# A change to a kernel

A Trainium2 kernel in raw Bass. Each change is traced through the code before it is run; then its result is given, and at the end why.

## The inputs

From the reference program:

~~~python
D_MODEL = 1024
BATCH = 1
SEQ = 1024
DEPTH = 1
MIX_WIDTH = D_MODEL
GLA_HEADS = 4
GLA_WIDTH = MIX_WIDTH // 2
GLA_DV = GLA_WIDTH // GLA_HEADS
GLA_DK = GLA_DV // 2
GLA_RANK = 16
GLA_TAU = 16.0
HG_HEADS = 4
HG_WIDTH = MIX_WIDTH - GLA_WIDTH
HG_DK = HG_WIDTH // HG_HEADS
HG_DV = HG_DK
CHUNK = 64
IN_SIZES = (GLA_HEADS * GLA_DK, GLA_HEADS * GLA_DK, GLA_WIDTH, GLA_WIDTH, GLA_RANK,
            HG_WIDTH, HG_WIDTH, HG_WIDTH, HG_WIDTH)
IN_COLS = GLA_HEADS * GLA_DK * 2 + GLA_WIDTH * 2 + GLA_RANK + HG_WIDTH * 4
N_GROUPS = 4
EXPERTS_PER_GROUP = 8
N_EXPERTS = N_GROUPS * EXPERTS_PER_GROUP
EXPERT_FF = D_MODEL // 4
TOP_K = 2
EPS = 1e-6
kernel_name = "hymba_gla_hgrn2_hmoe_adaln"
_drawn_inputs = setup_inputs
def setup_inputs(seed: int = 0) -> dict:
    key = jax.random.key(seed)
    ks = jax.random.split(key, 24)
    f32 = jnp.float32
    def nrm(k, shape, fan_in, mult=1.0):
        return jax.random.normal(k, shape, f32) * (mult * fan_in ** -0.5)
    L, D = DEPTH, D_MODEL
    return {
        "x": jax.random.normal(ks[0], (BATCH, SEQ, D), f32),
        "c": jax.random.normal(ks[1], (BATCH, D), f32),
        "w_ada": nrm(ks[2], (L, D, 6 * D), D, 0.5),
        "b_ada": 0.02 * jax.random.normal(ks[3], (L, 6 * D), f32),
        "norm1_g": 1.0 + 0.02 * jax.random.normal(ks[4], (L, D), f32),
        "w_in": nrm(ks[5], (L, D, IN_COLS), D),
        "gla_w_a2": nrm(ks[6], (L, GLA_RANK, GLA_HEADS * GLA_DK), GLA_RANK),
        "gla_b_a": 0.1 * jax.random.normal(ks[7], (L, GLA_HEADS * GLA_DK), f32),
        "gla_norm_g": 1.0 + 0.02 * jax.random.normal(ks[8], (L, GLA_DV), f32),
        "hg_norm_g": 1.0 + 0.02 * jax.random.normal(ks[9], (L, HG_DV), f32),
        "hg_lb_logits": 0.1 * jax.random.normal(ks[10], (L + 1, HG_WIDTH), f32),
        "w_out": nrm(ks[11], (L, MIX_WIDTH, D), MIX_WIDTH),
        "norm2_g": 1.0 + 0.02 * jax.random.normal(ks[12], (L, D), f32),
        "w_rg": nrm(ks[13], (L, D, N_GROUPS), D),
        "b_rg": 0.01 * jax.random.normal(ks[14], (L, N_GROUPS), f32),
        "w_re": nrm(ks[15], (L, D, N_EXPERTS), D),
        "b_re": 0.01 * jax.random.normal(ks[16], (L, N_EXPERTS), f32),
        "w_exp_gate": nrm(ks[17], (L, N_EXPERTS, D, EXPERT_FF), D),
        "w_exp_up": nrm(ks[18], (L, N_EXPERTS, D, EXPERT_FF), D),
        "w_exp_down": nrm(ks[19], (L, N_EXPERTS, EXPERT_FF, D), EXPERT_FF),
        "w_ada_final": nrm(ks[20], (D, 2 * D), D, 0.5),
        "b_ada_final": 0.02 * jax.random.normal(ks[21], (2 * D,), f32),
        "norm_f_g": 1.0 + 0.02 * jax.random.normal(ks[22], (D,), f32),
    }
def setup_inputs(seed=0):
    import zlib
    import numpy as np
    out = dict(_drawn_inputs(seed))
    spreads = {}
    factors = {'norm1_g': 5.477,
     'gla_b_a': 5.729,
     'gla_norm_g': 8.0,
     'hg_norm_g': 8.0,
     'hg_lb_logits': 4.004,
     'norm2_g': 5.421,
     'b_rg': 8.0,
     'b_re': 8.0,
     'norm_f_g': 8.839,
     'b_ada_final': 2.698}
    for name, (base, spread) in spreads.items():
        noise = np.random.default_rng([zlib.crc32(name.encode()), seed]).standard_normal(out[name].shape)
        drawn = base * np.exp(spread * noise) if base else spread * noise
        out[name] = __import__('jax').numpy.asarray(drawn.astype(out[name].dtype))
    for name, factor in factors.items():
        out[name] = (out[name] * factor).astype(out[name].dtype)
    return out
~~~

## The kernel

This version passes the check below. Parts that the changes do not touch are left out, as marked.

~~~python
from contextlib import ExitStack
import concourse.bass as bass
from concourse import mybir
F32 = mybir.dt.float32
F32R = mybir.dt.float32r
BF16 = mybir.dt.bfloat16
I32 = mybir.dt.int32
U32 = mybir.dt.uint32
U8 = mybir.dt.uint8
ALU = mybir.AluOpType
ACT = mybir.ActivationFunctionType
AX = mybir.AxisListType.X
P = 128
EPS = 1e-6
C = 96
# ... lines 16 to 21 left out
def layer_kernel(nc, x, c, w_ada, b_ada, norm1_g, w_in, gla_w_a2, gla_b_a, gla_norm_g, hg_norm_g,
                 hg_lb_logits, w_out, norm2_g, w_rg, b_rg, w_re, b_re, w_exp_gate, w_exp_up,
                 w_exp_down, w_ada_final, b_ada_final, norm_f_g, out):
    T, D = x.shape[1], x.shape[2]
    NT = T // P
    KD = D // P
    HALF = 512
    NE, FF = w_exp_gate.shape[1], w_exp_gate.shape[3]
    NG = w_rg.shape[2]
# ... lines 31 to 33 left out
    NX = (2 * T) // C
    MX = (T - 1) // C
    NSLOT = (NE + NX) * C
    PLANE = 2 * T
    PAD = 7 * T
# ... lines 39 to 69 left out
    jobs = []
# ... lines 71 to 97 left out
        return UNIT_ADA[u + 1] if u + 1 < UNITS else None
    def row_jobs(v):
        return [("row", v, 0), ("row", v, 1)] if v else []
# ... lines 101 to 108 stand in the diff
    jobs += [(0,) + j for j in gv_jobs(0)] + row_jobs(UNIT_ADA[0])
    for u in range(UNITS):
        if u + 1 < UNITS:
            jobs += [(u + 1,) + j for j in ahead_jobs(u + 1)]
        jobs += [("khT", u, 0), ("khT", u, 1)]
        gates = [(u,) + j for j in gate_jobs(u)]
        before_row = ROW_STEP.get(u, 0) // 4 if is_gla(u) else 0
        jobs += gates[:before_row] + row_jobs(unit_row(u)) + gates[before_row:]
        if u + 1 < UNITS:
            jobs += [(u + 1,) + j for j in woven_jobs(u + 1)]
# ... lines 119 to 125 stand in the diff
    for u in range(UNITS):
        for t in range(NT):
            for h in range(heads(u)):
# ... lines 129 to 132 left out
    with ExitStack() as ctx:
        def at(name, kb, shape, dt=F32):
            return nc.alloc_sbuf_tensor_at(name, shape, dt, offset=BASE + int(kb * KB))
        def sem(name):
            return ctx.enter_context(nc.semaphore(name))
# ... lines 138 to 185 left out
        IDENT = at("IDENT", 196, [P, P])
# ... lines 187 to 222 left out
        TICK = small("TICK", [P, 1])
# ... lines 224 to 231 left out
        XG = at("XG", 104, [P, 4, D])
# ... lines 233 to 248 left out
        EM = rtmp("EM", [P, NT, NE])
        SCR = rtmp("SCR", [P, NT, NE])
        OHG = rtmp("OHG", [P, NT, NG])
        GD = rtmp("GD", [P, NT, NG])
        PEN = rtmp("PEN", [P, NT, NG])
        V8 = rtmp("V8", [P, 10, NT])
        assert rt[0] <= 196
        rt[0] = 196.5
        M1 = rtmp("M1", [P, NT, NE])
        M2 = rtmp("M2", [P, NT, NE])
        MB = rtmp("MB", [P, NT * NE], BF16, 2)
        RK = rtmp("RK", [P, NT, NE])
        CNT = rtmp("CNT", [P, NE])
        NXE = rtmp("NXE", [P, NE])
# ... lines 263 to 277 stand in the diff
        IDX = at("IDX", 200.5, [C, NE + NX], U32)
        IDXC = at("IDXC", 200.75, [C, 4], U32)
        IDXS = at("IDXS", 200.78125, [C, 2], U32)
        XE = at("XE", 200.8125, [1, NX], I32)
        NXI = at("NXI", 200.9375, [1, 1], I32)
        ZT = at("ZT", 133, [C, NE + NX], U32)
# ... lines 284 to 287 left out
        PS = ctx.enter_context(nc.psum_tensor("PS", [P, 8 * HALF], F32))
        PJ = [PS[:, i * HALF:(i + 1) * HALF] for i in range(2)]
# ... lines 290 to 294 left out
        XB = [PS[:, b * HALF:(b + 1) * HALF] for b in X_BANK]
        COL = [PS[:, b * HALF:b * HALF + KD] for b in (7, 0)]
        SQ = PS[:, 2 * HALF:4 * HALF]
# ... lines 298 to 303 stand in the diff
        YS = [TP, YP[0].rearrange("p (b n) -> p b n", b=2), YP[1].rearrange("p (b n) -> p b n", b=2)]
        SUM_ON_PE = 4
        def halves(ap):
            return ap.rearrange("p (b n) -> p b n", b=2)
        xn_d = nc.dram_tensor("xn_rows", [T, D], F32, kind="Internal").ap()
        tab_d = nc.dram_tensor("slot_tokens", [NSLOT, 1], U32, kind="Internal").ap()
        ot_d = nc.dram_tensor("head_outputs", [7, P, T], F32, kind="Internal").ap()
        ada_d = nc.dram_tensor("ada_rows", [6, D], F32, kind="Internal").ap()
        gain_d = nc.dram_tensor("ada_gains", [4, D], F32, kind="Internal").ap()
# ... lines 313 to 322 left out
        rows_in = sem("rows_in")
# ... lines 324 to 341 left out
        wo_free = sem("wo_free")
        ios = sem("iotas")
        consts = sem("consts")
        pj_ready = sem("pj_ready")
        pj_free = [sem("pj_free0"), sem("pj_free1")]
# ... lines 347 to 374 left out
        r2 = sem("r2")
        xn_ready = sem("xn_ready")
        wrt_in = sem("wrt_in")
# ... lines 378 to 392 stand in the diff
        att_mul = sem("att_mul")
        atth_ready = sem("atth_ready")
        xg_in = [sem(f"xg_in{s}") for s in range(4)]
        idxc = sem("idxc")
# ... lines 397 to 412 left out
        idxg_ready = sem("idxg_ready")
# ... lines 414 to 434 left out
        def _(sp):
            def load_x(g):
                sp.dma_start(XR[:, 2 * g:2 * g + 2, :], x_rows[:, 2 * g:2 * g + 2, :]).then_inc(x_in[g], 16)
            def load_early(v):
                for k in range(KD):
                    n = EARLY.index(v) * KD + k
                    if n >= 8:
                        sp.wait_ge(ast_used, n - 7)
                    sp.dma_start(AST[:, n % 8, :], ada_slice(v, k)).then_inc(slab_in[n % 8], 16)
            def load_chunk(n):
                slot, col = chunk_slot[n], chunk_col[n]
                sp.dma_start(WF[:, slot, :, :], win[:, :, col:col + P]).then_inc(w_raw[slot], 16)
# ... lines 447 to 463 left out
            for n in range(WSLOTS, len(chunk_col)):
                before = max(m for m in range(n) if chunk_slot[m] == chunk_slot[n])
                sp.wait_ge(pj_ready, last_use[before] + 1)
                load_chunk(n)
            sp.wait_ge(pj_ready, number[(UNITS - 1,) + gv_jobs(UNITS - 1)[-1]] + 1)
            def load_wo(v):
                sp.dma_start(WOR[:, v, :], wo_rows[:, v, :]).then_inc(slab_in[v], 16)
            load_wo(0)
            load_wo(1)
            for i in range(3):
                sp.wait_ge(ot_st[i], 16 * ((14 - i + 2) // 3))
            sp.wait_ge(e_mul, ITEMS * UNITS)
            for v in range(8):
                if v < 7:
                    sp.dma_start(OTR[v][:], ot_d[v]).then_inc(slab_in[v], 16)
                if v + 2 < 8:
                    load_wo(v + 2)
            sp.wait_ge(o_ready, len(steps))
            for t in range(NT):
                sp.dma_start(X1[:, t, :], x_rows[:, t, :]).then_inc(x_in[t // 2], 16)
            def load_gate_up(e, s, done):
                sp.dma_start(WGU[s][:, 0], w_exp_gate[0, bass.ds(e, 1)].rearrange("a (p k) f -> p (a k) f", k=KD)).then_inc(done, 16)
                sp.dma_start(WGU[s][:, 1], w_exp_up[0, bass.ds(e, 1)].rearrange("a (p k) f -> p (a k) f", k=KD)).then_inc(done, 16)
            def load_down(e, s, done):
                sp.dma_start(WDN[s][:, :, :], w_exp_down[0, bass.ds(e, 1)].rearrange("a (j p) n -> p (a j) n", p=P)).then_inc(done, 16)
# ... lines 489 to 491 left out
            for t in range(NT - 1):
                sp.wait_ge(xn_ready, t + 1)
                sp.dma_start(xn_d[t * P:(t + 1) * P, :], XN[:, t % 2, :]).then_inc(xn_st[t % 2], 16)
# ... lines 495 to 503 stand in the diff
                    load_gate_up(4 * it + s, s, wexp_in[s])
                    sp.wait_ge(y_ready, 4 * it + (s - 3))
                    load_down(4 * it + s, s, wdn_in[s])
            sp.wait_ge(y_ready, NE)
            sp.wait_ge(nx_ready, 1)
            nx = sp.value_load(NXI[:, :], min_val=0, max_val=NX)
            with sp.If(nx > 0):
                sp.sem_inc(x_go, 1)
                with sp.Fori(0, NX) as i:
                    with sp.If(nx > i):
                        sp.wait_ge(x_go, i + 1)
# ... lines 515 to 517 left out
            for s in range(2):
                sp.wait_ge(y_st[s], 16 * NE // 2)
            sp.wait_ge(extras_done, 1)
            ys_rows = ys_d.rearrange("(k t p) d -> p k t d", p=P, t=NT)
            for t in range(NT):
                sp.dma_start(YG[t][:, :, :], ys_rows[:, 0:3:2, t, :]).then_inc(yg_in[t], 16)
            for t in range(NT):
                sp.wait_ge(out_ready, t + 1)
                sp.dma_start(out_rows[:, t, :], OUTT[:, t % 4, :]).then_inc(out_st[t % 4], 16)
            for s in range(4):
                sp.wait_ge(out_st[s], 16 * NT // 4)
        @block.gpsimd
        def _(pool):
            nc.gpsimd.memset(IDENT[:], 0.0).then_inc(ios, 1)
            nc.gpsimd.memset(ONESF[:], 1.0).then_inc(ios, 1)
            nc.gpsimd.memset(ZT[:], PAD).then_inc(zt_ready, 1)
            pool.iota(IOI[:], [[1, P]], base=0, channel_multiplier=0).then_inc(ios, 1)
            pool.iota(IOJ[:], [[0, P]], base=0, channel_multiplier=1).then_inc(ios, 1)
            pool.wait_ge(ios, 4)
            nc.gpsimd.affine_select(out=IDENT[:], in_=IDENT[:], compare_op=ALU.not_equal, fill=1.0, base=0,
                                    pattern=[[-1, P]], channel_multiplier=1).then_inc(ios, 1)
            pool.wait_ge(zt_ready, 1)
            pool.dma_start(tab_d.rearrange("(p n) a -> p (n a)", p=C), ZT[:]).then_inc(table_zero, 16)
# ... lines 541 to 563 left out
            pool.dma_start(GT1B[:], gain_d[0:1, :].to_broadcast([P, D])).then_inc(gt1_in, 16)
            pool.wait_ge(ot_st[2], 16 * 4)
            pool.dma_start(BR[:, 0:NG], b_rg.to_broadcast([P, NG])).then_inc(br_in, 16)
            pool.dma_start(BR[:, NG:], b_re.to_broadcast([P, NE])).then_inc(br_in, 16)
            pool.iota(TID[:], [[PLANE, 2], [P, NT]], base=0, channel_multiplier=1).then_inc(ios, 1)
            pool.iota(PR[:], [[-1, NE]], base=NE, channel_multiplier=0,
                      allow_small_or_imprecise_dtypes=True).then_inc(ios, 1)
            pool.iota(EC[:], [[C, NE]], base=0, channel_multiplier=0,
                      allow_small_or_imprecise_dtypes=True).then_inc(ios, 1)
# ... lines 573 to 615 stand in the diff
                nc.gpsimd.tensor_copy(IDXS[:, par:par + 1], IDX[:, bass.ds(n, 1)]).then_inc(idxs, 1)
                pool.wait_ge(idxs, n + 1)
                nc.gpsimd.tensor_tensor(TICK[:], IDENT[:, 0:1], IDENT[:, 0:1], ALU.add)
                pool.indirect_dma_start(
                    out=ys_d, out_offset=bass.IndirectOffsetOnAxis(ap=IDXS[:, par:par + 1], axis=0),
                    in_=YB[0:C, par, :], in_offset=None,
                    bounds_check=PLANE + T - 1, oob_is_err=False).then_inc(y_st[par], 16)
# ... lines 623 to 629 left out
                for s in range(4):
                    scatter(4 * it + (s - 7), (s + 1) % 2)
                    gather(it, s, False)
# ... lines 633 to 639 stand in the diff
                        nc.gpsimd.tensor_copy(IDXC[:, 0:1], IDXG[:, bass.ds(i + NE, 1)]).then_inc(xidx, 1)
                        pool.wait_ge(xidx, i + 1)
                        nc.gpsimd.tensor_tensor(TICK[:], IDENT[:, 0:1], IDENT[:, 0:1], ALU.add)
                        pool.indirect_dma_start(
                            out=XG[0:C, 0, :], out_offset=None, in_=xn_d,
                            in_offset=bass.IndirectOffsetOnAxis(ap=IDXC[:, 0:1], axis=0),
                            bounds_check=T - 1, oob_is_err=False).then_inc(xxg_in, 16)
                        pool.wait_ge(xyev, i + 1)
                        nc.gpsimd.tensor_copy(IDXS[:, 0:1], IDX[:, bass.ds(i + NE, 1)]).then_inc(xidxs, 1)
                        pool.wait_ge(xidxs, i + 1)
                        nc.gpsimd.tensor_tensor(TICK[:], IDENT[:, 0:1], IDENT[:, 0:1], ALU.add)
                        pool.indirect_dma_start(
                            out=ys_d, out_offset=bass.IndirectOffsetOnAxis(ap=IDXS[:, 0:1], axis=0),
                            in_=YB[0:C, 0, :], in_offset=None,
                            bounds_check=PLANE + T - 1, oob_is_err=False).then_inc(x_done, 16)
# ... lines 655 to 659 left out
        def _(act):
# ... lines 661 to 683 left out
            act.wait_ge(table_zero, 16)
            def high(u, name):
                n = chunk_at[(u, name)]
                slot = chunk_slot[n]
                act.wait_ge(w_raw[slot], 16 * chunk_slot[0:n + 1].count(slot))
                A(WH[:, slot], WF[:, slot], ACT.Copy).then_inc(wh_ready, 1)
# ... lines 690 to 719 left out
            def k_evac(u, name, half):
# ... lines 721 to 725 left out
                if name == "q":
                    dk = P // heads(u)
                    A(Q[:, u % 2, hs], src, ACT.Copy, scale=float(dk) ** -0.5).then_inc(f, 1)
# ... lines 729 to 744 left out
            def log_gate(u):
# ... lines 746 to 748 left out
                else:
                    h = u - GLA_UNITS
                    for half in range(2):
                        n = number[(u, "f", half)]
                        act.wait_ge(pj_free[n % 2], n // 2 + 1)
# ... lines 754 to 822 left out
            for u in range(UNITS):
# ... lines 824 to 868 left out
                if is_gla(u):
                    for _, i in gate_jobs(u):
                        n = number[(u, "gv", i)]
                        act.wait_ge(pj_free[n % 2], n // 2 + 1)
# ... lines 873 to 899 left out
                for h in range(nh):
                    vb = 2 * u + h if is_gla(u) else 4 + u - GLA_UNITS
                    for g in range(2):
# ... lines 903 to 905 left out
                        if u == UNITS - 1:
                            A(OTH[:, vb, g * HALF:(g + 1) * HALF], PJ[number[job] % 2], ACT.Copy, scale=gain).then_inc(oth7_ready, 1)
# ... lines 908 to 911 left out
                        A(OTS[i % 3][:], PJ[number[job] % 2], ACT.Copy, scale=gain).then_inc(f, 1)
# ... lines 913 to 917 left out
            def route_exps(g):
                hs = slice(g * NT // 2, (g + 1) * NT // 2)
                act.wait_ge(gd_ready, 2 * g + 1)
                A(GD[:, hs], GD[:, hs], ACT.Exp).then_inc(eg_ready, 1)
                act.wait_ge(gd_ready, 2 * g + 2)
                A(V8[:, 4, hs], V8[:, 3, hs], ACT.Exp).then_inc(eg_ready, 1)
# ... lines 924 to 938 left out
            act.dma_start(xn_d[(NT - 1) * P:NT * P, :], XN[:, (NT - 1) % 2, :]).then_inc(xn_st[(NT - 1) % 2], 16)
            for g in range(2):
                route_exps(g)
# ... lines 942 to 947 stand in the diff
                n = 4 * it + s
                act.wait_ge(wdn_in[s], 16 * it + 16)
                if not (first and s < 2):
# ... lines 951 to 953 left out
                if not (first and s < 2):
                    act.wait_ge(att_ready, 4 * it + (s - 1))
                A(SIL[:, s % 2], GU[s % 2][:, 0:FB * C].rearrange("p (j c) -> p j c", j=FB), ACT.Silu).then_inc(sil_ready, 1)
# ... lines 957 to 968 left out
            nx = act.value_load(NXI[:, :], min_val=0, max_val=NX)
            with act.If(nx > 0):
                with act.Fori(0, NX) as i:
                    with act.If(nx > i):
                        act.wait_ge(xgu, i + 1)
                        A(SIL[:, 0], GU[0][:, 0:FB * C].rearrange("p (j c) -> p j c", j=FB), ACT.Silu).then_inc(xsil, 1)
# ... lines 975 to 986 left out
        def _(v_):
            V = nc.vector
            cnt = [0]
            def link(ins):
                cnt[0] += 1
                ins.then_inc(dve, 1)
                v_.wait_ge(dve, cnt[0])
# ... lines 994 to 1017 left out
            def column(v, dst, gcol=None):
                v_.wait_ge(col_ready, EARLY.index(v) + 1)
# ... lines 1020 to 1046 left out
            def masks():
                v_.wait_ge(ios, 5)
# ... lines 1049 to 1060 left out
            def low(u, name):
                n = chunk_at[(u, name)]
                slot = chunk_slot[n]
                v_.wait_ge(wh_ready, n + 1)
                V.tensor_tensor(WL[:, slot], WF[:, slot], WH[:, slot].bitcast(F32), ALU.subtract).then_inc(wl_ready, 1)
# ... lines 1066 to 1068 left out
            def x_low(g):
                hs = slice(g * HALF, (g + 1) * HALF)
                for k in range(KD):
                    i = g * KD + k
                    v_.wait_ge(xh_ready, i + 1)
                    V.scalar_tensor_tensor(out=HFULL[:, k, hs], in0=XB[i], scalar=GS1[:, k:k + 1],
                                           in1=HT[:, k, hs].bitcast(F32), op0=ALU.mult,
                                           op1=ALU.subtract).then_inc(xt_done, 1)
# ... lines 1077 to 1135 left out
            def decay_steps(u):
# ... lines 1137 to 1150 left out
                first = [add, clamp] if is_gla(u) else [arrived]
# ... lines 1152 to 1271 left out
            def residual(t, half):
                hs = slice(half * HALF, (half + 1) * HALF)
                v_.wait_ge(wo_ready, 2 * t + half + 1)
                V.tensor_tensor(XTMP[:, hs], wo_bank(t, half), GT1B[:, hs], ALU.mult).then_inc(wo_free, 1)
                v_.wait_ge(wo_free, 2 * t + half + 1)
# ... lines 1277 to 1281 left out
            def x1_evac(t):
                if t >= 2:
                    v_.wait_ge(pj_ready, number[("lg", t - 2)] + 1)
                for half in range(2):
                    n = number[("x1T", t, half)]
                    v_.wait_ge(pj_ready, n + 1)
                    V.tensor_copy(X1T[:, t % 2, 4 * half:4 * half + 4, :],
                                  PJ[n % 2].rearrange("p (k n) -> p k n", k=4)).then_inc(pj_free[n % 2], 1)
                    v_.wait_ge(pj_free[n % 2], n // 2 + 1)
# ... lines 1291 to 1302 left out
            TH = NT // 2
            def bc_t(ap, w, n=TH):
                return ap.rearrange("p (a w) -> p a w", a=1).to_broadcast([P, n, w])
            def bc_w(ap, w):
                return ap.rearrange("p (t a) -> p t a", a=1).to_broadcast([P, TH, w])
            def bc_g(ap):
                return ap.rearrange("p t (g a) -> p (t g) a", a=1).to_broadcast([P, TH * NG, EG])
            def logits_evac(t):
# ... lines 1311 to 1313 left out
                V.scalar_tensor_tensor(out=LG[:, t, :], in0=PJ[n % 2][:, 0:W], scalar=RR[:, t:t + 1], in1=BR[:],
                                       op0=ALU.mult, op1=ALU.add).then_inc(pj_free[n % 2], 1)
                v_.wait_ge(pj_free[n % 2], n // 2 + 1)
            def router_rows():
                n = number[("rb", 0)]
                v_.wait_ge(pj_ready, n + 1)
                V.tensor_tensor(BR[:], BR[:], PJ[n % 2][:, 0:W], ALU.add).then_inc(pj_free[n % 2], 1)
                v_.wait_ge(pj_free[n % 2], n // 2 + 1)
                link(V.tensor_tensor(WRT[:], WRT[:], GS2[:].rearrange("p (k a) -> p k a", a=1).to_broadcast([P, KD, W]),
                                     ALU.mult))
            def choose(g):
# ... lines 1325 to 1340 left out
                def pick(mx, oh):
                    link(V.tensor_reduce(mx, em, AX, ALU.max))
                    link(V.tensor_tensor(scr, em, bc_w(mx, NE), ALU.is_ge))
                    link(V.tensor_tensor(scr, scr, bc_t(PR[:], NE), ALU.mult))
                    link(V.tensor_reduce(vq, scr, AX, ALU.max))
                    link(V.tensor_tensor(oh, scr, bc_w(vq, NE), ALU.is_equal))
                pick(v1, M1[:, hs])
                link(V.scalar_tensor_tensor(out=em, in0=M1[:, hs], scalar=-3.0 * BIG, in1=em, op0=ALU.mult, op1=ALU.add))
                pick(v2, M2[:, hs])
                V.tensor_tensor(MB[:, g * TH * NE:(g + 1) * TH * NE].rearrange("p (t e) -> p t e", t=TH),
# ... lines 1351 to 1364 stand in the diff
                    link(V.tensor_reduce(V8[:, 7, hs], EM[:, hs], AX, ALU.add))
                    last = V.tensor_copy(dst[:, k, hs], V8[:, 7, hs])
# ... lines 1367 to 1380 stand in the diff
            later_column(UNITS - 1)
            for t in range(1, 3):
                for half in range(2):
# ... lines 1384 to 1402 left out
            choose(0)
            residual(5, 1)
            x1_evac(4)
# ... lines 1406 to 1413 stand in the diff
            residual(7, 0)
            logits_evac(5)
            x1_evac(6)
            residual(7, 1)
            logits_evac(6)
            x1_evac(7)
# ... lines 1420 to 1459 stand in the diff
                    ks = slice(4 * b, 4 * b + 4)
                    i = V.tensor_tensor(dst, TP[:, b, 0:4 * C].rearrange("p (k n) -> p k n", k=4),
                                        GS2[:, ks].rearrange("p (k a) -> p k a", a=1).to_broadcast([P, 4, C]), ALU.mult)
                i.then_inc(scaled, 1)
                v_.wait_ge(scaled, count)
                for b in range(2):
                    dst = XGT[:, slot, 4 * b:4 * b + 4, :]
                    ks = slice(4 * b, 4 * b + 4)
                    i = V.tensor_tensor(dst, dst, SH2[:, ks].rearrange("p (k a) -> p k a", a=1).to_broadcast([P, 4, C]),
                                        ALU.add)
                i.then_inc(done, 1)
            def act_mul(par, done):
                V.tensor_tensor(ATT[:, par], SIL[:, par],
                                GU[par][:, FB * C:2 * FB * C].rearrange("p (j c) -> p j c", j=FB), ALU.mult).then_inc(done, 1)
            def y_evac(par, done):
                V.tensor_tensor(YB[0:C, par, 0:HALF], YP[par][0:C, 0:HALF], GT2B[0:C, 0:HALF], ALU.mult)
                V.tensor_tensor(YB[0:C, par, HALF:D], YP[par][0:C, HALF:D], GT2B[0:C, HALF:D], ALU.mult).then_inc(done, 1)
            def expert_step(it, s, first, last):
# ... lines 1478 to 1490 left out
                V.tensor_tensor(ATTL[:, s % 2], ATT[:, s % 2], ATTH[:, s % 2].bitcast(F32), ALU.subtract).then_inc(att_ready, 1)
                if not (first and s == 0):
                    par = (s + 1) % 2
                    v_.wait_ge(y_ready, 4 * it + s)
                    if not (first and s < 3):
                        v_.wait_ge(y_st[par], 16 * (2 * it) + 16 * ((s - 1) // 2))
# ... lines 1497 to 1504 stand in the diff
            for s in range(4):
                expert_step(NE // 4 - 1, s, False, True)
            v_.wait_ge(y_ready, NE)
            v_.wait_ge(y_st[1], 16 * (NE // 2 - 1))
            y_evac(1, y_ev)
# ... lines 1510 to 1515 stand in the diff
                        xgt_evac(0, xxgt_scaled, i + 1, xxgt)
                        v_.wait_ge(xsil, i + 1)
# ... lines 1518 to 1546 left out
        def _(pe):
            MM, TR = nc.tensor.matmul, nc.tensor.transpose
            def begin(job):
                n = number[job]
                if n >= 2:
                    pe.wait_ge(pj_free[n % 2], n // 2)
                return PJ[n % 2]
            def evacuated(job):
                n = number[job]
                pe.wait_ge(pj_free[n % 2], n // 2 + 1)
# ... lines 1557 to 1579 left out
            pe.wait_ge(ios, 5)
# ... lines 1581 to 1593 left out
            def k_job(u, name, half):
                hs = slice(half * HALF, (half + 1) * HALF)
                if name == "a":
# ... lines 1597 to 1600 left out
                    MM(ps, WA2[:, u * P:(u + 1) * P], GA[:, hs], start=True, stop=True).then_inc(pj_ready, 1)
# ... lines 1602 to 1605 left out
                else:
                    slot = chunk(u, name)
# ... lines 1608 to 1619 left out
            def q_part(u, part):
                half, first = part // 4, KD // 4 * (part % 4)
                hs = slice(half * HALF, (half + 1) * HALF)
                slot = chunk(u, "q")
# ... lines 1624 to 1777 left out
            for kind, i, *part in out_order:
                if kind == "wo":
                    half = part[0]
                    pe.wait_ge(wo_free, 2 * (i - 3) + half + 1)
# ... lines 1782 to 1784 left out
                elif kind == "rb":
                    pe.wait_ge(wrt_in, 32)
                    ps = begin(("rb", 0))
                    for k in range(KD):
                        last = MM(ps[:, 0:W], SH2[:, k:k + 1].to_broadcast([P, P]), WRT[:, k, :], start=(k == 0), stop=(k == KD - 1))
# ... lines 1790 to 1795 stand in the diff
                    ps = begin(("lg", i))
                    for k in range(KD):
                        last = MM(ps[:, 0:W], X1T[:, i % 2, k, :], WRT[:, k, :], start=(k == 0), stop=(k == KD - 1))
                    last.then_inc(pj_ready, 1)
                else:
                    pe.wait_ge(mb_ready, i + 1)
                    ps = begin(("rank", i))
                    lo, hi = 4 * i, 4 * i + 4
                    last = MM(ps[:, 0:4 * NE], UT[:], MB[:, lo * NE:hi * NE], start=True, stop=False)
# ... lines 1805 to 1867 left out
            nx = pe.value_load(NXI[:, :], min_val=0, max_val=NX)
# ... lines 1869 to 1914 left out
~~~

## The check

Each version is built for the chip and then run in the instruction-level simulator with its race detector on. The run must end, and the outputs must be finite and agree with the reference within bounds. A version can fail by a data race, a semaphore race, a deadlock, NaN or inf, wrong values, a read of memory that it has not written, or a refusal by the build. The simulator fills memory that was never written with NaN and refuses most reads of bytes that still belong to an earlier tile.

## Change 1, to the kernel above

~~~diff
--- before.py
+++ after.py
@@ -101,8 +101,8 @@
     TOGETHER = 3
     out_order = [("rb", 0), ("wo", 3, 0), ("x1T", 0), ("wo", 3, 1), ("lg", 0), ("x1T", 1), ("wo", 4, 0), ("lg", 1), ("x1T", 2),
                  ("wo", 4, 1), ("lg", 2), ("x1T", 3), ("wo", 5, 0), ("lg", 3), ("wo", 5, 1), ("x1T", 4), ("wo", 6, 0), ("lg", 4),
-                 ("rank", 0), ("wo", 6, 1), ("x1T", 5), ("wo", 7, 0), ("lg", 5), ("x1T", 6), ("wo", 7, 1), ("lg", 6), ("x1T", 7),
-                 ("lg", 7), ("rank", 1)]
+                 ("rank", 0), ("wo", 6, 1), ("x1T", 5), ("tab", 0), ("wo", 7, 0), ("lg", 5), ("x1T", 6), ("wo", 7, 1), ("lg", 6), ("x1T", 7),
+                 ("lg", 7), ("rank", 1), ("tab", 1)]
     X_BANK = [2, 3, 4, 5, 6, 1, 2, 3, 4, 5, 6, 7, 2, 3, 4, 5]
     X_AHEAD = 6
     jobs += [(0,) + j for j in k_jobs(0)]
@@ -119,7 +119,7 @@
             jobs += [(u + 1,) + j for j in gv_jobs(u + 1)]
         jobs += [("oT", u, h, g) for h in range(heads(u)) for g in range(2)]
     for kind, *i in out_order:
-        jobs += [] if kind == "wo" else [(kind, *i, 0), (kind, *i, 1)] if kind == "x1T" else [(kind, *i)]
+        jobs += [] if kind in ("wo", "tab") else [(kind, *i, 0), (kind, *i, 1)] if kind == "x1T" else [(kind, *i)]
     number = {j: n for n, j in enumerate(jobs)}
     assert len(number) == len(jobs)
     steps, step_at = [], {}
@@ -263,15 +263,19 @@
         XINC = rtmp("XINC", [P, NE])
         DX = rtmp("DX", [P, NE])
         assert rt[0] <= 200.5
-        CMP = at("CMP", 180, [1, NX, NE])
-        XEF = at("XEF", 183, [1, NX])
+        CMP = at("CMP", 132, [1, NX, NE])
+        XEF = at("XEF", 135, [1, NX])
+        ROH = [at("ROH0", 188, [P, NT, C], BF16), at("ROH1", 128, [P, NT, C], BF16)]
+        EID = [at("EID0", 189.5, [P, NT, 2 * NE], BF16), at("EID1", 129.5, [P, NT, 2 * NE], BF16)]
+        RIO = at("RIO", 202.5, [P, C])
+        TIH = at("TIH", 205.6875, [P, 2, NT])
+        TIL = at("TIL", 206.0, [P, 2, NT])
         PR = at("PR", 205.75, [P, NE])
         EC = at("EC", 205.875, [P, NE])
         ONEB = at("ONEB", 200.5, [P, P], BF16)
         XS = at("XS", 201.0, [1, NX])
         BR = at("BR", 205.25, [P, NG + NE])
         WPAIR = at("WPAIR", 205.5, [P, 2, NT])
-        SLOTP = at("SLOTP", 205.6875, [P, 2, NT], U32)
         SLOT = at("SLOT", 205.5625, [P, 2, NT], U32)
         TID = at("TID", 205.625, [P, 2, NT], U32)
         IDXG = at("IDXG", 201.0, [C, NE + NX], U32)
@@ -298,6 +302,7 @@
         WB = [PS[:, b * HALF:(b + 1) * HALF] for b in range(2, 8)]
         def wo_bank(t, half):
             return WB[2 * (t % 3) + half]
+        TAB = wo_bank(5, 1)
         SQX = at("SQX", 168, [P, D])
         GU = [PS[:, (2 + i) * HALF:(3 + i) * HALF] for i in range(2)]
         YP = [PS[:, (4 + 2 * i) * HALF:(6 + 2 * i) * HALF] for i in range(2)]
@@ -378,15 +383,14 @@
         gd_ready = sem("gd_ready")
         eg_ready = sem("eg_ready")
         mb_ready = sem("mb_ready")
-        slots_ready = sem("slots_ready")
+        onehot_ready = sem("onehot_ready")
         nx_ready = sem("nx_ready")
-        routed = sem("routed")
         table2_st = sem("table2_st")
-        table_done = sem("table_done")
+        tab_ready = sem("tab_ready")
         table_zero = sem("table_zero")
         zt_ready = sem("zt_ready")
-        table_st = sem("table_st")
-        idx_in = sem("idx_in")
+        xtab_in = sem("xtab_in")
+        xtab_ready = sem("xtab_ready")
         wexp_in = [sem(f"wexp_in{s}") for s in range(4)]
         wdn_in = [sem(f"wdn_in{s}") for s in range(4)]
         wdh_ready = sem("wdh_ready")
@@ -495,9 +499,6 @@
             sp.wait_ge(wo_ready, 2 * NT)
             for e in range(4):
                 load_expert(e, e, wexp_in[e], wdn_in[e])
-            sp.wait_ge(table_done, 1)
-            with nc.allow_non_contiguous_dma(reason="one index a slot"):
-                sp.dma_start(IDX[:, :], tab_d.rearrange("(s c) a -> c (s a)", c=C)).then_inc(idx_in, 16)
             with sp.Fori(1, NE // 4) as it:
                 for s in range(4):
                     sp.wait_ge(gu_ready, 4 * it + (s - 3))
@@ -573,43 +574,24 @@
             pool.iota(XS[:], [[1, NX]], base=0, channel_multiplier=0,
                       allow_small_or_imprecise_dtypes=True).then_inc(ios, 1)
             nc.gpsimd.memset(ONEB[:], 1.0).then_inc(ios, 1)
+            pool.iota(RIO[:], [[1, C]], base=0, channel_multiplier=0,
+                      allow_small_or_imprecise_dtypes=True).then_inc(ios, 1)
             for i, g in ((1, GT2), (2, SHC), (3, GSC)):
                 pool.wait_ge(gain_ready, i + 1)
                 pool.dma_start(gain_d[i:i + 1, :].rearrange("a (p k) -> p (a k)", k=KD), g[:]).then_inc(gain_st, 16)
-            pool.wait_ge(table_zero, 16)
-            pool.wait_ge(ios, 10)
-            for g in range(2):
-                pool.wait_ge(slots_ready, g + 1)
-                for k in range(2):
-                    for t in range(g * NT // 2, (g + 1) * NT // 2):
-                        pool.indirect_dma_start(
-                            out=tab_d, out_offset=bass.IndirectOffsetOnAxis(ap=SLOTP[:, k, t:t + 1], axis=0),
-                            in_=TID[:, k, t:t + 1], in_offset=None, bounds_check=NSLOT - 1,
-                            oob_is_err=False).then_inc(table_st, 16)
-            pool.wait_ge(table_st, 16 * 2 * NT)
-            pool.wait_ge(nx_ready, 1)
-            nx = pool.value_load(NXI[:, :], min_val=0, max_val=NX)
-            with pool.If(nx > 0):
-                for k in range(2):
-                    for t in range(NT):
-                        pool.indirect_dma_start(
-                            out=tab_d, out_offset=bass.IndirectOffsetOnAxis(ap=SLOT[:, k, t:t + 1], axis=0),
-                            in_=TID[:, k, t:t + 1], in_offset=None).then_inc(table2_st, 16)
-                pool.wait_ge(table2_st, 16 * 2 * NT)
-            nc.gpsimd.tensor_tensor(TICK[:], IDENT[:, 0:1], IDENT[:, 0:1], ALU.add).then_inc(table_done, 1)
             pool.wait_ge(idxg_ready, 1)
-            pool.wait_ge(routed, 1)
             for s in range(2):
                 pool.wait_ge(xn_st[s], 16 * NT // 2)
             def gather(it, s, first):
                 if not first:
                     pool.wait_ge(t_ready, 4 * it + (s - 3))
-                nc.gpsimd.tensor_copy(IDXC[:, s:s + 1], IDXG[:, bass.ds(4 * it + s, 1)]).then_inc(idxc, 1)
-                pool.wait_ge(idxc, 4 * it + (s + 1))
-                nc.gpsimd.tensor_tensor(TICK[:], IDENT[:, 0:1], IDENT[:, 0:1], ALU.add)
+                    nc.gpsimd.tensor_copy(IDXC[:, s:s + 1], IDXG[:, bass.ds(4 * it + s, 1)]).then_inc(idxc, 1)
+                    pool.wait_ge(idxc, 4 * it + (s - 3))
+                    nc.gpsimd.tensor_tensor(TICK[:], IDENT[:, 0:1], IDENT[:, 0:1], ALU.add)
+                column = IDXG[:, s:s + 1] if first else IDXC[:, s:s + 1]
                 pool.indirect_dma_start(
                     out=XG[0:C, s, :], out_offset=None, in_=xn_d,
-                    in_offset=bass.IndirectOffsetOnAxis(ap=IDXC[:, s:s + 1], axis=0),
+                    in_offset=bass.IndirectOffsetOnAxis(ap=column, axis=0),
                     bounds_check=T - 1, oob_is_err=False).then_inc(xg_in[s], 16)
             def scatter(n, par):
                 pool.wait_ge(y_ev, n + 1)
@@ -633,7 +615,19 @@
             for n in range(NE - 7, NE):
                 scatter(n, n % 2)
             pool.wait_ge(t_ready, NE)
+            pool.wait_ge(nx_ready, 1)
+            nx = pool.value_load(NXI[:, :], min_val=0, max_val=NX)
             with pool.If(nx > 0):
+                pool.wait_ge(table_zero, 16)
+                for k in range(2):
+                    for t in range(NT):
+                        pool.indirect_dma_start(
+                            out=tab_d, out_offset=bass.IndirectOffsetOnAxis(ap=SLOT[:, k, t:t + 1], axis=0),
+                            in_=TID[:, k, t:t + 1], in_offset=None).then_inc(table2_st, 16)
+                pool.wait_ge(table2_st, 16 * 2 * NT)
+                with nc.allow_non_contiguous_dma(reason="one index a slot"):
+                    pool.dma_start(IDX[:, NE:], tab_d.rearrange("(s c) a -> c (s a)", c=C)[:, NE:]).then_inc(xtab_in, 16)
+                pool.wait_ge(xtab_ready, 1)
                 with pool.Fori(0, NX) as i:
                     with pool.If(nx > i):
                         pool.wait_ge(x_go, i + 1)
@@ -942,6 +936,7 @@
             act.wait_ge(gain_st, 64)
             for i in range(2):
                 act.wait_ge(xn_st[i], 16 * NT // 2)
+            act.wait_ge(tab_ready, 1)
             for i, dst in ((1, GT2B), (2, SHF), (3, GSF)):
                 act.dma_start(dst[:], gain_d[i:i + 1, :].to_broadcast([P, D])).then_inc(rows_in, 16)
             def gates_up(it, s, first):
@@ -1351,14 +1346,39 @@
                                 M1[:, hs], M2[:, hs], ALU.add).then_inc(mb_ready, 1)
                 link(V.tensor_tensor(vd, v2, v1, ALU.subtract))
                 v_.sem_inc(gd_ready, 1)
-            def ranks(g):
+                for k, mk in enumerate((M1, M2)):
+                    for i, digit in enumerate((TIH, TIL)):
+                        V.tensor_tensor(EID[g][:, k * TH:(k + 1) * TH, i * NE:(i + 1) * NE], mk[:, hs],
+                                        bc_w(digit[:, k, hs], NE), ALU.mult)
+            def token_digits():
+                tif = V8[:, 8:10, :]
+                link(V.tensor_copy(tif, TID[:]))
+                link(V.tensor_single_scalar(SLOT[:], TID[:], 63, op=ALU.bitwise_and))
+                link(V.tensor_copy(TIL[:], SLOT[:]))
+                link(V.tensor_tensor(TIH[:], tif, TIL[:], ALU.subtract))
+                link(V.tensor_scalar(TIH[:], TIH[:], 1.0 / 64.0, -PAD / 64.0, ALU.mult, ALU.add))
+            def one_hots(g):
+                hs = slice(g * TH, (g + 1) * TH)
                 n = number[("rank", g)]
+                rank = PJ[n % 2][:, 0:TH * NE].rearrange("p (t e) -> p t e", t=TH)
+                picked = V8[:, 8 + g, :]
                 v_.wait_ge(pj_ready, n + 1)
+                V.tensor_tensor(SCR[:, 0:TH], rank, M1[:, hs], ALU.mult)
+                link(V.tensor_tensor(SCR[:, TH:NT], rank, M2[:, hs], ALU.mult))
+                link(V.tensor_reduce(picked, SCR[:], AX, ALU.add))
+                V.tensor_tensor(ROH[g][:], bc_t(RIO[:], C, NT), picked.rearrange("p (j a) -> p j a", a=1).to_broadcast([P, NT, C]),
+                                ALU.is_equal).then_inc(onehot_ready, 1)
                 if g == 1:
-                    link(V.tensor_copy(CNT[:], PJ[n % 2][:, TH * NE:(TH + 1) * NE]))
-                V.tensor_copy(RK[:, g * TH:(g + 1) * TH].rearrange("p t e -> p (t e)"),
-                              PJ[n % 2][:, 0:TH * NE]).then_inc(pj_free[n % 2], 1)
+                    V.tensor_copy(CNT[:], PJ[n % 2][:, TH * NE:(TH + 1) * NE])
+                V.tensor_copy(RK[:, hs], rank).then_inc(pj_free[n % 2], 1)
                 v_.wait_ge(pj_free[n % 2], n // 2 + 1)
+            def slot_table():
+                v_.wait_ge(tab_ready, 1)
+                link(V.tensor_copy(EM[0:C, 1, :], TAB[0:C, NE:2 * NE]))
+                link(V.scalar_tensor_tensor(out=EM[0:C, 0, :], in0=TAB[0:C, 0:NE], scalar=64.0, in1=EM[0:C, 1, :],
+                                            op0=ALU.mult, op1=ALU.add))
+                link(V.tensor_scalar(IDX[:, 0:NE], EM[0:C, 0, :], float(PAD), None, ALU.add))
+                V.tensor_single_scalar(IDXG[:, 0:NE], IDX[:, 0:NE], PLANE - 1, op=ALU.bitwise_and).then_inc(idxg_ready, 1)
             def picked_slots(hs, dst):
                 for k, mk in enumerate((M1, M2)):
                     link(V.tensor_tensor(EM[:, hs], SCR[:, hs], mk[:, hs], ALU.mult))
@@ -1367,14 +1387,8 @@
                     if k == 0:
                         link(last)
                 return last
-            def slots(g):
-                hs = slice(g * TH, (g + 1) * TH)
-                link(V.tensor_scalar(SCR[:, hs], RK[:, hs], float(C), float(NSLOT), ALU.is_ge, ALU.mult))
-                link(V.tensor_tensor(SCR[:, hs], SCR[:, hs], RK[:, hs], ALU.add))
-                link(V.tensor_tensor(SCR[:, hs], SCR[:, hs], bc_t(EC[:], NE), ALU.add))
-                picked_slots(hs, SLOTP).then_inc(slots_ready, 1)
-                v_.wait_ge(slots_ready, g + 1)
-            v_.wait_ge(ios, 10)
+            v_.wait_ge(ios, 11)
+            token_digits()
             v_.wait_ge(br_in, 32)
             for half in range(2):
                 residual(0, half)
@@ -1406,8 +1420,7 @@
             inverse_root(5)
             residual(6, 0)
             logits_evac(4)
-            ranks(0)
-            slots(0)
+            one_hots(0)
             residual(6, 1)
             x1_evac(5)
             inverse_root(6)
@@ -1420,40 +1433,39 @@
             inverse_root(7)
             logits_evac(7)
             choose(1)
-            ranks(1)
-            slots(1)
-            link(V.tensor_single_scalar(NXE[:], CNT[:], float(C), op=ALU.is_gt))
-            for m in range(2, MX + 1):
-                link(V.scalar_tensor_tensor(out=NXE[:], in0=CNT[:], scalar=float(C * m), in1=NXE[:],
-                                            op0=ALU.is_gt, op1=ALU.add))
-            link(V.memset(DX[:], 1.0))
-            link(V.tensor_tensor_scan(XINC[:], DX[:], NXE[:], 0.0, ALU.mult, ALU.add))
-            link(V.tensor_tensor(DX[:], XINC[:], NXE[:], ALU.subtract))
-            link(V.tensor_scalar(DX[:], DX[:], float(NE - 1), float(C), ALU.add, ALU.mult))
-            link(V.tensor_tensor(DX[:], DX[:], EC[:], ALU.subtract))
-            link(V.tensor_single_scalar(SCR[:], RK[:], float(C), op=ALU.is_ge))
-            link(V.tensor_tensor(SCR[:], SCR[:], bc_t(DX[:], NE, NT), ALU.mult))
-            link(V.tensor_tensor(SCR[:], SCR[:], RK[:], ALU.add))
-            link(V.tensor_tensor(SCR[:], SCR[:], bc_t(EC[:], NE, NT), ALU.add))
-            link(picked_slots(slice(0, NT), SLOT))
-            link(V.tensor_tensor(CMP[:], XINC[0:1, :].rearrange("p (a e) -> p a e", a=1).to_broadcast([1, NX, NE]),
-                                 XS[:].rearrange("p (x a) -> p x a", a=1).to_broadcast([1, NX, NE]), ALU.is_le))
-            link(V.tensor_reduce(XEF[:], CMP[:], AX, ALU.add))
-            link(V.tensor_scalar(XE[:], XEF[:], float(NE - 1), None, ALU.min))
-            V.tensor_copy(NXI[:], XINC[0:1, NE - 1:NE]).then_inc(nx_ready, 1)
-            vs, vp, ve = (V8[:, i, :] for i in (1, 2, 4))
-            v_.wait_ge(eg_ready, 4)
-            link(V.tensor_reduce(vs, GD[:], AX, ALU.add))
-            link(V.reciprocal(vp, vs))
-            link(V.tensor_scalar(vs, ve, 1.0, None, ALU.add))
-            link(V.reciprocal(vs, vs))
-            link(V.tensor_tensor(WPAIR[:, 0, :], vp, vs, ALU.mult))
-            link(V.tensor_tensor(WPAIR[:, 1, :], WPAIR[:, 0, :], ve, ALU.mult))
-            V.memset(XG[0:C], 0.0).then_inc(routed, 1)
-            v_.wait_ge(routed, 1)
-            v_.wait_ge(idx_in, 16)
-            V.tensor_single_scalar(IDXG[:], IDX[:], PLANE - 1, op=ALU.bitwise_and).then_inc(idxg_ready, 1)
-            v_.wait_ge(rows_in, 48)
+            one_hots(1)
+            slot_table()
+            def extra_counts():
+                link(V.tensor_single_scalar(NXE[:], CNT[:], float(C), op=ALU.is_gt))
+                for m in range(2, MX + 1):
+                    link(V.scalar_tensor_tensor(out=NXE[:], in0=CNT[:], scalar=float(C * m), in1=NXE[:],
+                                                op0=ALU.is_gt, op1=ALU.add))
+                link(V.memset(DX[:], 1.0))
+                link(V.tensor_tensor_scan(XINC[:], DX[:], NXE[:], 0.0, ALU.mult, ALU.add))
+                link(V.tensor_tensor(DX[:], XINC[:], NXE[:], ALU.subtract))
+                link(V.tensor_scalar(DX[:], DX[:], float(NE - 1), float(C), ALU.add, ALU.mult))
+                link(V.tensor_tensor(DX[:], DX[:], EC[:], ALU.subtract))
+            def extra_slots():
+                link(V.tensor_single_scalar(SCR[:], RK[:], float(C), op=ALU.is_ge))
+                link(V.tensor_tensor(SCR[:], SCR[:], bc_t(DX[:], NE, NT), ALU.mult))
+                link(V.tensor_tensor(SCR[:], SCR[:], RK[:], ALU.add))
+                link(V.tensor_tensor(SCR[:], SCR[:], bc_t(EC[:], NE, NT), ALU.add))
+                link(picked_slots(slice(0, NT), SLOT))
+            def extra_experts():
+                link(V.tensor_tensor(CMP[:], XINC[0:1, :].rearrange("p (a e) -> p a e", a=1).to_broadcast([1, NX, NE]),
+                                     XS[:].rearrange("p (x a) -> p x a", a=1).to_broadcast([1, NX, NE]), ALU.is_le))
+                link(V.tensor_reduce(XEF[:], CMP[:], AX, ALU.add))
+                link(V.tensor_scalar(XE[:], XEF[:], float(NE - 1), None, ALU.min))
+                V.tensor_copy(NXI[:], XINC[0:1, NE - 1:NE]).then_inc(nx_ready, 1)
+            def pair_weights():
+                vs, vp, ve = (V8[:, i, :] for i in (1, 2, 4))
+                v_.wait_ge(eg_ready, 4)
+                link(V.tensor_reduce(vs, GD[:], AX, ALU.add))
+                link(V.reciprocal(vp, vs))
+                link(V.tensor_scalar(vs, ve, 1.0, None, ALU.add))
+                link(V.reciprocal(vs, vs))
+                link(V.tensor_tensor(WPAIR[:, 0, :], vp, vs, ALU.mult))
+                link(V.tensor_tensor(WPAIR[:, 1, :], WPAIR[:, 0, :], ve, ALU.mult))
             def xgt_evac(slot, scaled, count, done):
                 for b in range(2):
                     dst = XGT[:, slot, 4 * b:4 * b + 4, :]
@@ -1497,8 +1509,11 @@
                     y_evac(par, y_ev)
             v_.wait_ge(t_ready, 1)
             xgt_evac(0, xgt_scaled, 1, xgt_ready)
-            for s in range(4):
+            for s, aside in enumerate((extra_counts, extra_slots, extra_experts, pair_weights)):
                 expert_step(0, s, True, False)
+                aside()
+                if s == 0:
+                    v_.wait_ge(rows_in, 48)
             with v_.Fori(1, NE // 4 - 1) as it:
                 for s in range(4):
                     expert_step(it, s, False, False)
@@ -1510,6 +1525,8 @@
             v_.wait_ge(y_st[0], 16 * (NE // 2))
             nx = v_.value_load(NXI[:, :], min_val=0, max_val=NX)
             with v_.If(nx > 0):
+                v_.wait_ge(xtab_in, 16)
+                V.tensor_single_scalar(IDXG[:, NE:], IDX[:, NE:], PLANE - 1, op=ALU.bitwise_and).then_inc(xtab_ready, 1)
                 with v_.Fori(0, NX) as i:
                     with v_.If(nx > i):
                         v_.wait_ge(xt_ready, i + 1)
@@ -1790,6 +1807,15 @@
                     last.then_inc(pj_ready, 1)
                 elif kind == "x1T":
                     transpose_x1(i)
+                elif kind == "tab":
+                    pe.wait_ge(onehot_ready, i + 1)
+                    if i == 0:
+                        pe.wait_ge(wo_free, 12)
+                    for j in range(NT):
+                        last = MM(TAB[0:C, 0:2 * NE], ROH[i][:, j, :], EID[i][:, j, :], start=(i == 0 and j == 0),
+                                  stop=(i == 1 and j == NT - 1))
+                    if i == 1:
+                        last.then_inc(tab_ready, 1)
                 elif kind == "lg":
                     for half in range(2):
                         evacuated(("x1T", i, half))
~~~

### Trace

**1. Inventory.**
- Order and jobs: `("tab", 0)` and `("tab", 1)` enter `out_order`; "tab" gets no PJ number.
- Buffers: `CMP`, `XEF` move to 132 and 135. New are `ROH`, `EID`, `RIO`, `TIH` (on the old `SLOTP` bytes) and `TIL`. `TAB = wo_bank(5, 1)`.
- Semaphores: `slots_ready`, `routed`, `table_done`, `table_st`, `idx_in` go; `onehot_ready`, `tab_ready`, `xtab_in`, `xtab_ready` come.
- SP: the `IDX` load goes.
- Pool: `RIO` iota; the slot scatter goes; the first four gathers read `IDXG` directly; the full table is built only inside `nx > 0`.
- ACT: waits `tab_ready` before `GT2B`, `SHF`, `GSF`.
- Vector: `token_digits`, `one_hots`, `slot_table`; extras and pair weights run between the first expert steps; the `XG` memset goes.
- PE: 16 matmuls into `TAB`.

**2. Arithmetic of the table.** T=1024, so PLANE=2048, PAD=7168, NX=21. `TID` runs from 0 to 1023 and from 2048 to 3071. `TIL` is 0..63 and `TIH` is tid/64 − 112, from −112 to −65. Both are integers below 256 in size, so bf16 holds them exactly. Slot (c, e) receives at most one pair; `scalar=64.0`, then the low digit, then `+PAD`, returns tid. An empty slot gives 0 + 7168 = PAD, the value `ZT` used to place. For a rank of 96 or more no `RIO` element matches, so nothing is added. `IDXG` of an empty slot is 7168 & 2047 = 1024, above `T - 1`, so the gather skips it; the scatter index 7168 exceeds 3071 and is skipped too. The values agree with the old table.

**3. Index agreement.** In `one_hots`, `SCR[:, 0:TH]` uses M1 and `SCR[:, TH:NT]` uses M2, so `picked` index j = k·TH + t. `EID[g][:, k * TH:(k + 1) * TH, ...]` has the same j. For g=1, `hs` selects t=4..7 and j still covers 0..7. `ROH[i][:, j, :]` is [128, 96] and `EID[i][:, j, :]` is [128, 64], giving 96 partitions by 64 columns.

**4. PSUM bank of `TAB`.** wo_bank(5, 1) = WB[5] = bank 7. Does another group use it between the two halves? Tile 6 takes banks 2 and 3, tile 7 takes 4 and 5, PJ is 0 and 1. `wo_free >= 12` means residual(5, 1) has read bank 7. The one `start` at i=0, j=0 clears bits for the bank on quadrants 0 to 2; the other 15 matmuls accumulate. The Trainium skill's PSUM page says clearing is per bank and quadrant, so groups in other banks do not disturb it. `YP[1]` covers bank 7 later, but expert matmuls need gathered rows, which need `idxg_ready`, which follows the vector reads of `TAB`. No collision shows.

**5. Deadlock around tab 0.** PE order is wo(6,0), lg 4, rank 0, wo(6,1), x1T 5, tab 0. Vector runs residual(6,0), logits_evac(4), one_hots(0). The second half of x1T 5 shares rank 0's PJ bank and waits for the `RK` copy, which is in one_hots(0). That needs only rank 0. Tab 0 waits `onehot_ready` 1 from the same function. Tab 1 waits 2, after choose(1) and rank 1. ACT waits `tab_ready` after `route_exps`, so choose(1) is not held back. No cycle forms.

**6. Unlinked vector writes.** The `EID` writes at the end of `choose` carry no increment. PE waits on the later `ROH` increment; the vector queue is strict FIFO and the update fires at completion, so the earlier writes are covered. The two products into `SCR` cover different halves, and the link after the second precedes the reduction. `CNT` is first read after the `pj_free` wait. `M2` is linked inside `pick`.

**7. Counts.** The `ios` increments are five for the masks, then TID, PR, EC, XS, ONEB and RIO: 11, matching `v_.wait_ge(ios, 11)`. For `idxc`, the first four gathers no longer increment; at it=1, s=0 the wait is 4−3 = 1, at it=7, s=3 it is 28. Both match. `rows_in` 48 is awaited after expert step 0; the first `y_evac` with `GT2B` falls in step 1 or later, because of `not (first and s == 0)`.

**8. Overlaying addresses.** IDX (200.5, 212 bytes) lies on ONEB (256 bytes). The first IDX write follows `tab_ready`, after rank 1 on PE, so the ones are finished with. CMP spans 132 to 134.625 and covers ZT at 133; ACT waits `table_zero` early, and the vector work depends on ACT. ROH1 and EID1 end at 130.5, below CMP. The tenants of 188 to 190.5, and whether expert buffers cover EM, SCR or V8, stand in omitted lines.

**9. XS and IDXG.** Both start at 201.0. Is XS still wanted when `slot_table` writes `IDXG[:, 0:NE]`? Partition 0 gets 128 bytes over XS's 84. `extra_experts` reads `XS` later, in expert step 2; the old code compared first and wrote IDXG afterwards. This is a real clobber. Token ids read as fp32 are denormals, so `XINC <= XS` holds only where XINC is 0. For x=0 that equals the right answer; for x of 1 or more, `XE` would name the first overflowing expert. `NXI` comes from XINC and stays right. The damage needs two or more extra blocks. Both accesses are on the vector queue with linked work between, so no race follows.

**10. Are there two extras?** 2048 pairs over 32 experts average 64 against a capacity of 96. Biases shared by all tokens (`b_rg`, `b_re` at about 0.08, shift near 0.3) are small against token logits near 6, since `norm2_g` is scaled by 5.421. The spread of counts is estimated at 11 to 14, so 96 lies over two spreads up. No overflow, or one, is more likely than two.

**11. XG without the memset.** Skipped rows keep whatever lay at 104 to 120 KB. Could they be NaN? Only if never written; the earlier tenants are in omitted lines. Finite rubbish reaches only its own slot column, whose scatter is skipped. The gathers still follow the vector through `idxg_ready`.

**12. Extras on Pool.** `table_zero`, the scatter, `table2_st`, the load with `xtab_in`, the vector AND and `xtab_ready` form a chain without a cycle. SLOT precedes `nx_ready` on the vector queue.

**13. Weighing.** One fault is certain in the text, the lost XS, but it acts only with two or more extra blocks and would give wrong values. The riskiest new access otherwise is the read of unfilled XG rows, closed for outputs by the scatter's `bounds_check=PLANE + T - 1`. The forecast is a pass, with wrong values as the main alternative.

Verdict before the run: it passes the check (chance of passing: 64 in 100).

### Result

The version read memory that it had not written, or went out of bounds.

~~~text
RuntimeError: Attempt to read data for sbuf tensor XS_199 (id: 156) accessed memory that's potentially conflicting with
  - IDXG_204 (line 135, 
~~~

## Trying a fix

Step 9 of the trace found this fault. The message's `XS_199` is read by `extra_experts` after `slot_table` wrote `IDXG_204`. Both start at 201.0, so IDXG's 128 bytes cover the 84 of XS. The indices must be made again at their use.

~~~diff
--- before.py
+++ after.py
@@ -1453,6 +1453,8 @@
                 link(picked_slots(slice(0, NT), SLOT))
             def extra_experts():
+                link(V.memset(DX[:], 1.0))
+                link(V.tensor_tensor_scan(NXE[:], DX[:], DX[:], -1.0, ALU.mult, ALU.add))
                 link(V.tensor_tensor(CMP[:], XINC[0:1, :].rearrange("p (a e) -> p a e", a=1).to_broadcast([1, NX, NE]),
-                                     XS[:].rearrange("p (x a) -> p x a", a=1).to_broadcast([1, NX, NE]), ALU.is_le))
+                                     NXE[0:1, 0:NX].rearrange("p (x a) -> p x a", a=1).to_broadcast([1, NX, NE]), ALU.is_le))
                 link(V.tensor_reduce(XEF[:], CMP[:], AX, ALU.add))
                 link(V.tensor_scalar(XE[:], XEF[:], float(NE - 1), None, ALU.min))
~~~

From -1, the scan over ones gives 0, 1, 2 and on; its first 21 values replace XS. `DX` and `NXE` are no longer needed then, and both writes are linked. The `XS` iota stays, so `ios` still reaches 11, and no new space is used. The remaining risk is a later clash hidden by this one: `CMP`, `XEF` or the operands of `pair_weights` against left-out expert buffers. A pass is more likely. Chance of passing: 72 in 100.

The patched version passed the check.

The run confirms that `extra_experts` no longer depends on overwritten bytes; it was not run on a chip. The patch cures the fault: the indices 0 to 20 are made where they are used. It costs two linked Vector instructions and leaves the `XS` tensor and its iota without a printed reader, the iota kept for the `ios` count. The run does not show whether these inputs have an extra block. The 128 bytes named before the run are those that `slot_table` writes; `IDXG` itself takes 212 bytes of a partition. Making the indices again is one cure, not the only one: `XS` could also keep bytes of its own.

## Why change 1 failed

The deciding rule is in the check's text: the simulator refuses most reads of bytes that still belong to an earlier tile. It applies here for every input, since `extra_experts()` stands under no condition.

In the kernel before the change the overlay held, because the `CMP` compare preceded the single `IDXG` write on the same Vector queue.

A chip would compare against token indices, or 1024 for an expert without a token. Read as fp32 these are denormals or zero, so where any expert overflows, every `XE` entry would name the first that does. Results go wrong where the extra blocks belong to two or more experts, which needs `nx` of at least two; whether these inputs reach that is not shown.

The trace in hindsight. Step 9 reached the fault and misjudged it, concluding "The damage needs two or more extra blocks." That assumed that only wrong output values could fail the version, and left the check's rule on reads unapplied. `extra_experts` is the third entry of the tuple in `for s, aside in enumerate((extra_counts, extra_slots, extra_experts, pair_weights))`, so it runs whatever the routing.

Step 10 then estimated overflow counts, which cannot matter to that refusal. Step 13 should have ranked the certain read fault first instead of writing "it acts only with two or more extra blocks".

The other suspicion, step 11's `XG` rows without the memset, remains in the patched version, which passed; no check failure comes from it there. The recounted figures of steps 2, 4 and 7 stand.

To carry over. When a change moves a write or a read of hand-placed SBUF tensors, recheck every pair sharing bytes for read-before-overwrite order. A late read of bytes that another tensor has overwritten is, in most cases, refused by this checker whether or not the value reaches an output.
